# Placement of the normalised-activation double buffer inside the shared SBUF arena

A Trainium2 kernel in raw Bass, reviewed for correctness before it was run.

## The reference

~~~python
import jax, jax.numpy as jnp
from jax import lax
import numpy as np
D_MODEL = 1024
BATCH = 1
SEQ = 1024
DEPTH = 2
DEC_BATCH = 8
DEC_SEQ = 1
PAST_LEN = 4096
PAGE_SIZE = 128
N_A_LAYERS = DEPTH // 2
N_B_LAYERS = DEPTH - N_A_LAYERS
HEAD_DIM = 64
A_GROUPS = ((128, 1), (512, 4), (2048, 16))
N_GROUPS = len(A_GROUPS)
A_HEADS = D_MODEL // (2 * HEAD_DIM)
B_HEADS = D_MODEL // HEAD_DIM
B_KV_HEADS = 2
B_WINDOW = 128
D_FF = 2816
CONV_W = 3
ROPE_THETA = 10000.0
EPS = 1e-6
BLOCK = 128
kernel_name = "yoco_dilated_swa_sink_convffn_step"
def rms_norm(x, g):
    xf = x.astype(jnp.float32)
    y = xf * lax.rsqrt(jnp.mean(xf * xf, axis=-1, keepdims=True) + EPS)
    return (y * g.astype(jnp.float32)).astype(x.dtype)
def rope(x, pos):
    half = HEAD_DIM // 2
    inv_freq = ROPE_THETA ** (-jnp.arange(half, dtype=jnp.float32) / half)
    ang = pos.astype(jnp.float32)[:, None] * inv_freq[None, :]
    cos = jnp.cos(ang)[:, None, :]
    sin = jnp.sin(ang)[:, None, :]
    xf = x.astype(jnp.float32)
    x1, x2 = xf[..., :half], xf[..., half:]
    return jnp.concatenate([x1 * cos - x2 * sin, x2 * cos + x1 * sin], axis=-1).astype(x.dtype)
def softmax_lse(s):
    m = jnp.max(s, axis=-1, keepdims=True)
    e = jnp.exp(s - m)
    den = jnp.sum(e, axis=-1, keepdims=True)
    return e / den, (m + jnp.log(den))[..., 0]
def banded_attention(q, k, v, max_dist):
    n, L, H, hd = q.shape
    kvh = k.shape[2]
    rep = H // kvh
    blk = min(BLOCK, L)
    nb = -(-L // blk)
    pad = nb * blk - L
    qb = jnp.pad(q, ((0, 0), (0, pad), (0, 0), (0, 0))).reshape(n, nb, blk, kvh, rep, hd)
    span = max_dist + blk
    idx = jnp.arange(nb)[:, None] * blk + jnp.arange(span)[None, :]
    kpad = ((0, 0), (max_dist, pad), (0, 0), (0, 0))
    kb = jnp.pad(k, kpad)[:, idx]
    vb = jnp.pad(v, kpad)[:, idx]
    kpos = idx - max_dist
    qpos = jnp.arange(nb)[:, None] * blk + jnp.arange(blk)[None, :]
    dist = qpos[:, :, None] - kpos[:, None, :]
    valid = (dist >= 0) & (dist <= max_dist) & (kpos[:, None, :] >= 0)
    s = jnp.einsum('nbqgrd,nbkgd->nbgrqk', qb, kb).astype(jnp.float32) * (hd ** -0.5)
    s = jnp.where(valid[None, :, None, None], s, -jnp.inf)
    p, lse = softmax_lse(s)
    o = jnp.einsum('nbgrqk,nbkgd->nbqgrd', p.astype(v.dtype), vb)
    o = o.reshape(n, nb * blk, H, hd)[:, :L]
    lse = lse.transpose(0, 1, 4, 2, 3).reshape(n, nb * blk, H)[:, :L]
    return o, lse
def dilated_attention_prompt(q, k, v, window, dil):
    n, S, H, hd = q.shape
    L = S // dil
    def split(t):
        return t.reshape(n, L, dil, H, hd).transpose(0, 2, 1, 3, 4).reshape(n * dil, L, H, hd)
    o, lse = banded_attention(split(q), split(k), split(v), window // dil)
    o = o.reshape(n, dil, L, H, hd).transpose(0, 2, 1, 3, 4).reshape(n, S, H, hd)
    lse = lse.reshape(n, dil, L, H).transpose(0, 2, 1, 3).reshape(n, S, H)
    return o, lse
def dilated_attention_sample(q, k_new, v_new, kv_cache, window, dil):
    n, T, H, hd = q.shape
    wb = kv_cache.shape[2]
    kc = jnp.concatenate([kv_cache[:, 0].astype(k_new.dtype), k_new], axis=1)
    vc = jnp.concatenate([kv_cache[:, 1].astype(v_new.dtype), v_new], axis=1)
    m = jnp.arange(window // dil + 1)
    idx = wb + jnp.arange(T)[:, None] - m[None, :] * dil
    valid = idx >= 0
    idxc = jnp.maximum(idx, 0)
    kg = kc[:, idxc]
    vg = vc[:, idxc]
    s = jnp.einsum('nthd,ntmhd->nthm', q, kg).astype(jnp.float32) * (hd ** -0.5)
    s = jnp.where(valid[None, :, None, :], s, -jnp.inf)
    p, lse = softmax_lse(s)
    o = jnp.einsum('nthm,ntmhd->nthd', p.astype(vc.dtype), vg)
    new_cache = jnp.stack([kc[:, T:], vc[:, T:]], axis=1)
    return o, lse, new_cache
def a_mixer(hn, pos, caches, w_in, q_g, k_g, w_out):
    n, T, _ = hn.shape
    qkv = (hn @ w_in).reshape(n, T, 3, N_GROUPS, A_HEADS, HEAD_DIM)
    outs, lses, rows = [], [], []
    for g, (window, dil) in enumerate(A_GROUPS):
        q = rope(rms_norm(qkv[:, :, 0, g], q_g[g]), pos)
        k = rope(rms_norm(qkv[:, :, 1, g], k_g[g]), pos)
        v = qkv[:, :, 2, g]
        if caches is None:
            o, lse = dilated_attention_prompt(q, k, v, window, dil)
            keep = min(window, T)
            new = jnp.stack([k[:, T - keep:], v[:, T - keep:]], axis=1)
        else:
            o, lse, new = dilated_attention_sample(q, k, v, caches[g], window, dil)
        outs.append(o)
        lses.append(lse)
        rows.append(new)
    wts = jax.nn.softmax(jnp.stack(lses, axis=0), axis=0)
    o = jnp.einsum('gnthd,gnth->nthd', jnp.stack(outs, axis=0), wts.astype(outs[0].dtype))
    return o.reshape(n, T, A_HEADS * HEAD_DIM) @ w_out, rows
def shared_kv(h, pos, kv_norm_g, w_kv, k_norm_g):
    n, T, _ = h.shape
    kv = (rms_norm(h, kv_norm_g) @ w_kv).reshape(n, T, 2, B_KV_HEADS, HEAD_DIM)
    k = rope(rms_norm(kv[:, :, 0], k_norm_g), pos)
    return k, kv[:, :, 1]
def b_attention_sample(q, kc, vc, pos):
    n, T, H, hd = q.shape
    K = kc.shape[1]
    kpos = PAST_LEN + T - K + jnp.arange(K)
    dist = pos[:, None] - kpos[None, :]
    valid = (dist >= 0) & (dist < B_WINDOW)
    qg = q.reshape(n, T, B_KV_HEADS, H // B_KV_HEADS, hd)
    s = jnp.einsum('ntgrd,nkgd->ntgrk', qg, kc).astype(jnp.float32) * (hd ** -0.5)
    s = jnp.where(valid[None, :, None, None, :], s, -jnp.inf)
    p, lse = softmax_lse(s)
    o = jnp.einsum('ntgrk,nkgd->ntgrd', p.astype(vc.dtype), vc)
    return o.reshape(n, T, H, hd), lse.reshape(n, T, H)
def conv_ffn(hn, conv_state, w_up, conv_w, conv_b, w_down):
    T = hn.shape[1]
    u = hn @ w_up
    uc = jnp.concatenate([conv_state.astype(u.dtype), u], axis=1)
    c = sum((conv_w[j] * uc[:, j:j + T] for j in range(CONV_W)), conv_b)
    gate, val = jnp.split(c, 2, axis=-1)
    return (jax.nn.silu(gate) * val) @ w_down, uc[:, T:]
def trunk(x, sample, a_caches, b_cache, conv_state, attn_norm_g, ffn_norm_g, a_w_in, a_q_norm_g,
          a_k_norm_g, a_w_out, b_kv_norm_g, b_w_kv, b_k_norm_g, b_w_q, b_q_norm_g, b_sinks, b_w_out,
          ffn_w_up, ffn_conv_w, ffn_conv_b, ffn_w_down):
    n, T, _ = x.shape
    pos = (PAST_LEN if sample else 0) + jnp.arange(T)
    h = x
    new_a = [[] for _ in A_GROUPS]
    new_conv = []
    k_sh = v_sh = new_b = None
    for layer in range(DEPTH):
        hn = rms_norm(h, attn_norm_g[layer])
        if layer < N_A_LAYERS:
            caches = [c[layer] for c in a_caches] if sample else None
            mix, rows = a_mixer(hn, pos, caches, a_w_in[layer], a_q_norm_g[layer],
                                a_k_norm_g[layer], a_w_out[layer])
            for g in range(N_GROUPS):
                new_a[g].append(rows[g])
        else:
            if layer == N_A_LAYERS:
                k_sh, v_sh = shared_kv(h, pos, b_kv_norm_g, b_w_kv, b_k_norm_g)
                if sample:
                    k_sh = jnp.concatenate([b_cache[:, 0].astype(k_sh.dtype), k_sh], axis=1)
                    v_sh = jnp.concatenate([b_cache[:, 1].astype(v_sh.dtype), v_sh], axis=1)
                    new_b = jnp.stack([k_sh[:, T:], v_sh[:, T:]], axis=1)
                else:
                    keep = min(B_WINDOW, T)
                    new_b = jnp.stack([k_sh[:, T - keep:], v_sh[:, T - keep:]], axis=1)
            j = layer - N_A_LAYERS
            q = (hn @ b_w_q[j]).reshape(n, T, B_HEADS, HEAD_DIM)
            q = rope(rms_norm(q, b_q_norm_g[j]), pos)
            if sample:
                o, lse = b_attention_sample(q, k_sh, v_sh, pos)
            else:
                o, lse = banded_attention(q, k_sh, v_sh, B_WINDOW - 1)
            o = o * jax.nn.sigmoid(lse - b_sinks[j].astype(jnp.float32))[..., None].astype(o.dtype)
            mix = o.reshape(n, T, B_HEADS * HEAD_DIM) @ b_w_out[j]
        h = h + mix
        cs = conv_state[layer] if sample else jnp.zeros((n, CONV_W - 1, 2 * D_FF), h.dtype)
        f, ncs = conv_ffn(rms_norm(h, ffn_norm_g[layer]), cs, ffn_w_up[layer], ffn_conv_w[layer],
                          ffn_conv_b[layer], ffn_w_down[layer])
        h = h + f
        new_conv.append(ncs)
    a_out = [jnp.stack(r, axis=0) for r in new_a]
    return h, a_out, new_b, jnp.stack(new_conv, axis=0)
def setup_inputs(seed: int = 0) -> dict:
    key = jax.random.key(seed)
    ks = iter(jax.random.split(key, 40))
    def nrm(shape, scale):
        return scale * jax.random.normal(next(ks), shape, jnp.float32)
    def gain(shape):
        return 1.0 + 0.05 * jax.random.normal(next(ks), shape, jnp.float32)
    def a_cache(window):
        return nrm((N_A_LAYERS, DEC_BATCH, 2, min(window, PAST_LEN), A_HEADS, HEAD_DIM), 1.0)
    tap_bias = (jnp.arange(CONV_W) == CONV_W - 1).astype(jnp.float32)[None, :, None]
    return {
        "x_prompt": nrm((BATCH, SEQ, D_MODEL), 1.0),
        "x_sample": nrm((DEC_BATCH, DEC_SEQ, D_MODEL), 1.0),
        "cache_a_kv_w128": a_cache(A_GROUPS[0][0]),
        "cache_a_kv_w512": a_cache(A_GROUPS[1][0]),
        "cache_a_kv_w2048": a_cache(A_GROUPS[2][0]),
        "cache_b_kv": nrm((DEC_BATCH, 2, min(B_WINDOW, PAST_LEN), B_KV_HEADS, HEAD_DIM), 1.0),
        "state_ffn_conv": nrm((DEPTH, DEC_BATCH, CONV_W - 1, 2 * D_FF), 1.0),
        "attn_norm_g": gain((DEPTH, D_MODEL)),
        "ffn_norm_g": gain((DEPTH, D_MODEL)),
        "a_w_in": nrm((N_A_LAYERS, D_MODEL, 3 * N_GROUPS * A_HEADS * HEAD_DIM), D_MODEL ** -0.5),
        "a_q_norm_g": gain((N_A_LAYERS, N_GROUPS, HEAD_DIM)),
        "a_k_norm_g": gain((N_A_LAYERS, N_GROUPS, HEAD_DIM)),
        "a_w_out": nrm((N_A_LAYERS, A_HEADS * HEAD_DIM, D_MODEL), (A_HEADS * HEAD_DIM) ** -0.5),
        "b_kv_norm_g": gain((D_MODEL,)),
        "b_w_kv": nrm((D_MODEL, 2 * B_KV_HEADS * HEAD_DIM), D_MODEL ** -0.5),
        "b_k_norm_g": gain((HEAD_DIM,)),
        "b_w_q": nrm((N_B_LAYERS, D_MODEL, B_HEADS * HEAD_DIM), D_MODEL ** -0.5),
        "b_q_norm_g": gain((N_B_LAYERS, HEAD_DIM)),
        "b_sinks": nrm((N_B_LAYERS, B_HEADS), 1.0),
        "b_w_out": nrm((N_B_LAYERS, B_HEADS * HEAD_DIM, D_MODEL), (B_HEADS * HEAD_DIM) ** -0.5),
        "ffn_w_up": nrm((DEPTH, D_MODEL, 2 * D_FF), D_MODEL ** -0.5),
        "ffn_conv_w": nrm((DEPTH, CONV_W, 2 * D_FF), 0.3) + tap_bias,
        "ffn_conv_b": nrm((DEPTH, 2 * D_FF), 0.02),
        "ffn_w_down": nrm((DEPTH, D_FF, D_MODEL), D_FF ** -0.5),
    }
def reference(x_prompt, x_sample, cache_a_kv_w128, cache_a_kv_w512, cache_a_kv_w2048, cache_b_kv,
              state_ffn_conv, attn_norm_g, ffn_norm_g, a_w_in, a_q_norm_g, a_k_norm_g, a_w_out,
              b_kv_norm_g, b_w_kv, b_k_norm_g, b_w_q, b_q_norm_g, b_sinks, b_w_out,
              ffn_w_up, ffn_conv_w, ffn_conv_b, ffn_w_down):
    weights = (attn_norm_g, ffn_norm_g, a_w_in, a_q_norm_g, a_k_norm_g, a_w_out, b_kv_norm_g,
               b_w_kv, b_k_norm_g, b_w_q, b_q_norm_g, b_sinks, b_w_out,
               ffn_w_up, ffn_conv_w, ffn_conv_b, ffn_w_down)
    y_prompt, a_p, b_p, conv_p = trunk(x_prompt, False, None, None, None, *weights)
    y_sample, a_s, b_s, conv_s = trunk(
        x_sample, True, (cache_a_kv_w128, cache_a_kv_w512, cache_a_kv_w2048),
        cache_b_kv, state_ffn_conv, *weights)
    return (y_prompt, y_sample, a_p[0], a_s[0], a_p[1], a_s[1], a_p[2], a_s[2], b_p, b_s, conv_p, conv_s)
_drawn_inputs = setup_inputs
def setup_inputs(seed=0):
    import zlib
    import numpy as np
    out = dict(_drawn_inputs(seed))
    spreads = {}
    factors = {'a_q_norm_g': 7.068, 'b_q_norm_g': 8.0, 'b_sinks': 7.785}
    for name, (base, spread) in spreads.items():
        noise = np.random.default_rng([zlib.crc32(name.encode()), seed]).standard_normal(out[name].shape)
        drawn = base * np.exp(spread * noise) if base else spread * noise
        out[name] = __import__('jax').numpy.asarray(drawn.astype(out[name].dtype))
    for name, factor in factors.items():
        out[name] = (out[name] * factor).astype(out[name].dtype)
    return out
~~~

## The kernel before

This version failed with a data race:

~~~text
RaceCondition: Single-core race (core 0)
WRITE(arena) without proper synchronization with prior op READ(arena) which is DVE instruction #1068, but this WRITE is only synchronized with DVE instructions through #1067.
Prior Instruction I-4150 : DVE TensorCopy wait:S[stored1]>=288 out=[dt.float32@arena_set+4128:[[10800, 128], [1, 344]]] in=[dt.float32@arena_set:[[10800, 128], [1, 344]]]  update:S[chunk_out]++1
Current Instruction I-4155 : DVE TensorScalarPtr out=[dt.float32@arena_set:[[10800, 128], [1, 1032]]] in=[dt.float32@hT_set:[[8256, 128], [1, 1032]], dt.float32@norm_g_set+24:[[40, 128], [1, 1]], dt.float32@rinv_set:[[1032, 128], [1, 1032]]] op0=AluOpType.mult reverse0=False op1=AluOpType.mult reverse1=False apply_transpose=False is_tensor_scalar_addr=False is_scalar_tensor_tensor=True is_tensor_tensor_scan=False negate_second_output=False  update:S[n_x]++1
~~~

Parts that the change does not touch are left out, as marked.

~~~python
from contextlib import ExitStack
import numpy as np
import concourse.bass as bass
from concourse import mybir
F32 = mybir.dt.float32
F32R = mybir.dt.float32r
BF16 = mybir.dt.bfloat16
ALU = mybir.AluOpType
ACT = mybir.ActivationFunctionType
AX_X = mybir.AxisListType.X
P = 128
D = 1024
KC = D // P
SEQ = 1024
NS = 8
T = SEQ + NS
NT = 3
TH = T // NT
HD = 64
DFF = 2816
FC = DFF // P
PAST = 4096
GROUPS = ((128, 1), (512, 4), (2048, 16))
NG = len(GROUPS)
A_PAIRS = 4
B_CHUNKS = 8
EPS = 1e-6
SCALE = HD ** -0.5
MASKED = -1e30
RING = 3
BODY = 6
A_CHUNKS = 36
NTILE = SEQ // P
U_QKV = RING
U_AOUT = U_QKV + A_CHUNKS
U_FFN0 = U_AOUT + 4
FFN_TURNS = FC // 2
FFN_UNITS = 6 * FFN_TURNS
U_KV = U_FFN0 + FFN_UNITS
U_BQ = U_KV + 2
U_BOUT = U_BQ + B_CHUNKS
U_FFN1 = U_BOUT + 8
U_END = U_FFN1 + FFN_UNITS
C_ID, C_ONES, C_BLK, C_ROT, C_E64, C_E128 = 0, 128, 256, 384, 512, 520
C_MQ, C_MK = 528, 1040
C_COS, C_SIN = 1552, 1552 + T
C_END = C_SIN + T
CUR, PREV_A, BOTH, PREV_B = range(4)
# ... lines 49 to 102 left out
def build(nc, a, outs):
    with ExitStack() as ctx:
        def sb(name, shape, dt=F32):
            return ctx.enter_context(nc.sbuf_tensor(name, shape, dt))
        def sem(name):
            return ctx.enter_context(nc.semaphore(name))
# ... lines 109 to 134 left out
        ARENA = 10800
        arena = sb("arena", [P, ARENA])
        acc = ctx.enter_context(nc.psum_tensor("acc", [P, 6, 512], F32))
        aux = ctx.enter_context(nc.psum_tensor("aux", [P, 2, 512], F32))
# ... lines 139 to 141 left out
        rot = cst[:, C_ROT:C_ROT + P]
        def carve(*sizes):
            at, views = 0, []
            for s in sizes:
# ... lines 146 to 149 left out
        scratch = nc.dram_tensor("scratch", [46, P, T], F32).ap()
# ... lines 151 to 222 left out
                self.o_norm = sem(f"{p}_o_norm")
                self.o_hi = sem(f"{p}_o_hi")
                self.o_go = sem(f"{p}_o_go")
                self.seen = sem(f"{p}_seen")
                self.o_lo = sem(f"{p}_o_lo")
        SA, SB = Attn("a"), Attn("b")
        class Sample:
            def __init__(self, p):
                self.cols = sem(f"{p}_cols")
                self.cache = [sem(f"{p}_cache{i}") for i in range(4)]
                self.prep = sem(f"{p}_prep")
                self.moved = sem(f"{p}_moved")
                self.kt = sem(f"{p}_kt")
                self.scored = sem(f"{p}_scored")
                self.step = sem(f"{p}_step")
                self.act = sem(f"{p}_act")
                self.pe = sem(f"{p}_pe")
                self.out = sem(f"{p}_out")
                self.fin = sem(f"{p}_fin")
        ZA, ZB = Sample("sa"), Sample("sb")
        MA, MB = Mixer(NG), Mixer(1)
        PV0 = {id(MA): 0, id(MB): 2 * len(MB.batches)}
        def unit_at(u0, m=0, i=0):
            assert m % RING == 0
            if m:
                return u0 % RING, u0 + m * i, u0 // RING + (m // RING) * i
            return u0 % RING, u0, u0 // RING
        def load(sp, src, u0, m=0, i=0):
            slot, u, _ = unit_at(u0, m, i)
            sp.wait_ge(lo_ready, u - RING + 1)
            sp.dma_start(w_raw[:, slot, :].rearrange("p (k n) -> p k n", n=src.shape[-1]), src) \
                .then_inc(w_landed[slot], 16)
        def split_hi(act, u0, m=0, i=0):
            slot, u, use = unit_at(u0, m, i)
            act.wait_ge(w_landed[slot], 16 * use)
            act.wait_ge(w_used, u - RING + 1)
            act.copy(w_hi[:, slot, :], w_raw[:, slot, :]).then_inc(hi_ready, 1)
        def split_ahead(act, u0, m=0, i=0):
            if m or u0 + 2 < U_END:
                split_hi(act, u0 + 2, m, i)
        def split_lo(pool, u0, m=0, i=0):
            slot, u, _ = unit_at(u0, m, i)
            pool.wait_ge(hi_ready, u + 1)
            pool.tensor_tensor(w_lo[:, slot, :], w_raw[:, slot, :], w_hi[:, slot, :].bitcast(F32),
                               ALU.subtract).then_inc(lo_ready, 1)
        def units_pool(pool, u0, u1):
            loops = (u1 - u0) // RING
            with pool.Fori(0, loops) as i:
                for e in range(RING):
                    split_lo(pool, u0 + e, RING, i)
            for u in range(u0 + RING * loops, u1):
                split_lo(pool, u)
        def product(pe, out, whi, wlo, ahi, alo, first, last):
            pe.matmul(out, whi, ahi, start=first, stop=False)
            pe.matmul(out, whi, alo, start=False, stop=False)
            return pe.matmul(out, wlo, ahi, start=False, stop=last)
        def normed_product(pe, slot, n):
            w1 = w_hi[:, slot, :].rearrange("p (k n) -> p k n", n=P)
            w2 = w_lo[:, slot, :].rearrange("p (k n) -> p k n", n=P)
            for j in range(KC):
                pe.wait_ge(n_lo, 8 * n + j + 1)
                for t in range(NT):
                    mm = product(pe, acc_set(0)[:, t, :], w1[:, j, :], w2[:, j, :],
                                 xh[:, j, TH * t:TH * t + TH], xl[:, j, TH * t:TH * t + TH], j == 0, j == KC - 1)
                    if j == KC - 1:
                        yield mm
        def thirds(x):
            return x.rearrange("p (t n) -> p t n", n=TH)
        def acc_set(n):
            return acc[:, 3 * (n % 2):3 * (n % 2) + 3, 0:TH]
        def wcols(w, c, width=P):
            return w.rearrange("(k p) (c n) -> p k c n", p=P, n=width)[:, :, c, :]
        w_in = a["a_w_in"].rearrange("l k n -> (l k) n")
        w_aout = a["a_w_out"].rearrange("l k n -> (l k) n")
        w_q = a["b_w_q"].rearrange("l k n -> (l k) n")
        w_bout = a["b_w_out"].rearrange("l k n -> (l k) n")
        xs = carve(1024, 1024, 512, 512, 1024, 1024)
        x_stage, cw_stage, st_stage = xs[0:2], xs[2:4], xs[4:6]
        y_stage = xs[0:2]
        xp = a["x_prompt"].rearrange("b s d -> (b s) d")
        xsm = a["x_sample"].rearrange("b s d -> (b s) d")
        def rows_in_sp(sp):
            sp.dma_start(cst[:], a["consts"][:, 0:528]).then_inc(ident_in, 16)
            for n in range(NTILE + 1):
                if n >= 2:
                    sp.wait_ge(x_turned, n - 1)
                if n < NTILE:
                    sp.dma_start(x_stage[n % 2], xp[P * n:P * n + P, :]).then_inc(x_in[n % 2], 16)
                else:
                    sp.dma_start(x_stage[n % 2][0:NS], xsm).then_inc(x_in[n % 2], 16)
                if n == 1:
                    for u in range(U_QKV, U_QKV + 3):
                        load(sp, wcols(w_in, u - U_QKV), u)
        def tables_sp(sp):
            gains = [a["attn_norm_g"][0], a["ffn_norm_g"][0], a["b_kv_norm_g"], a["attn_norm_g"][1],
                     a["ffn_norm_g"][1]]
            for n, g in enumerate(gains):
                sp.dma_start(norm_rows[KC * n:KC * n + KC, :], g.rearrange("(k p) -> k p", p=P)).then_inc(tab_in, 16)
            sp.wait_ge(gain_rows_set, 1)
            for half in (0, HD):
                for c0, n, g in [(4 * e, 4, a["a_q_norm_g"][0, e]) for e in range(NG)] + \
                        [(12 + 4 * e, 4, a["a_k_norm_g"][0, e]) for e in range(NG)] + \
                        [(36, 1, a["b_k_norm_g"]), (38, 8, a["b_q_norm_g"][0])]:
                    sp.dma_start(head_rows[c0:c0 + n, half:half + HD],
                                 g.unsqueeze(0).to_broadcast([n, HD])).then_inc(tab_in, 16)
            sp.dma_start(sink_rows, a["b_sinks"][0].rearrange("(c h) -> c h", h=2)).then_inc(tab_in, 16)
            sp.dma_start(sink_col[:], a["b_sinks"][0].unsqueeze(1).to_broadcast([16, NS]).unsqueeze(2)) \
                .then_inc(const_in, 16)
            sp.dma_start(rope[:], a["consts"][:, C_COS:C_END].rearrange("p (a t) -> p a t", a=2)) \
                .then_inc(const_in, 16)
            m_raw = f_stage
            sp.dma_start(m_raw, a["consts"][:, C_MQ:C_COS]).then_inc(const_in, 16)
            for l in range(2):
                for t in range(3):
                    sp.dma_start(cw_stage[l][0:2 * FC, P * t:P * t + P],
                                 a["ffn_conv_w"][l, t].rearrange("(c f) -> c f", f=P)).then_inc(tab_in, 16)
                sp.dma_start(cw_stage[l][0:2 * FC, 3 * P:4 * P],
                             a["ffn_conv_b"][l].rearrange("(c f) -> c f", f=P)).then_inc(tab_in, 16)
                for t in range(2):
                    sp.dma_start(st_stage[l][2 * FC * t:2 * FC * (t + 1), :].rearrange("c (s f) -> c s f", f=P),
                                 a["state_ffn_conv"][l, :, t, :].rearrange("s (c f) -> c s f", f=P)) \
                        .then_inc(tab_in, 16)
        CONSTS_IN = 16 * 3
        TABLES_IN = 16 * (5 + 16 + 1 + 2 * 6)
        f_stage = arena[:, 6144:7168]
        head_rows, norm_rows = arena[0:46, 7168:7296], arena[0:5 * KC, 7296:7424]
        sink_rows = arena[0:B_CHUNKS, 7424:7426]
        def rows_in_pe(pe):
            pe.wait_ge(ident_in, 16)
            for n in range(NTILE + 1):
                pe.wait_ge(x_in[n % 2], 16 * (n // 2 + 1))
                if n >= 3:
                    pe.wait_ge(h_set, 2 * (n - 3) + 2)
                rows = P if n < NTILE else NS
                for c in range(KC):
                    mm = pe.transpose(acc[:, (2 * n + c // 4) % 6, P * (c % 4):P * (c % 4) + rows],
                                      x_stage[n % 2][0:rows, P * c:P * c + P], ident[0:rows, 0:rows])
                mm.then_inc(x_turned, 1)
            pe.wait_ge(tab_in, TABLES_IN)
            pe.transpose(aux[:, 1, 0:46], head_rows, ident[0:46, 0:46])
            pe.transpose(aux[:, 1, 64:64 + 5 * KC], norm_rows, ident[0:5 * KC, 0:5 * KC])
            pe.transpose(aux[0:2, 1, 128:128 + B_CHUNKS], sink_rows, ident[0:B_CHUNKS, 0:B_CHUNKS]) \
                .then_inc(gains_turned, 1)
            pe.wait_ge(gains_set, 3)
            for l in range(2):
                if l:
                    pe.wait_ge(tab_set, 2)
                for t in range(4):
                    mm = pe.transpose(aux[:, 0, 2 * FC * t:2 * FC * (t + 1)], cw_stage[l][0:2 * FC, P * t:P * t + P],
                                      ident[0:2 * FC, 0:2 * FC])
                mm.then_inc(tab_turned, 1)
                for half in range(2):
                    pe.wait_ge(tab_set, 3 * l + half) if l or half else None
                    for s in range(4):
                        q = 4 * half + s
                        mm = pe.transpose(aux[:, 1, 4 * FC * s:4 * FC * (s + 1)],
                                          st_stage[l][0:4 * FC, P * q:P * q + P], ident[0:4 * FC, 0:4 * FC])
                    mm.then_inc(tab_turned, 1)
                    pe.wait_ge(tab_set, 3 * l + half + 2)
        def rows_in_dve(v):
            v.memset(head_rows, 1.0).then_inc(gain_rows_set, 1)
            for n in range(NTILE + 1):
                v.wait_ge(x_turned, n + 1)
                rows = P if n < NTILE else NS
                for b in range(2):
                    v.tensor_copy(hT[:, 4 * b:4 * b + 4, P * n:P * n + rows],
                                  acc[:, (2 * n + b) % 6, :].rearrange("p (c n) -> p c n", n=P)[:, :, 0:rows]) \
                        .then_inc(h_set, 1)
            v.wait_ge(gains_turned, 1)
            v.tensor_copy(head_g[:], aux[:, 1, 0:46]).then_inc(gains_set, 1)
            v.tensor_copy(norm_g[:].rearrange("p n k -> p (n k)"), aux[:, 1, 64:64 + 5 * KC]).then_inc(gains_set, 1)
            v.tensor_copy(sink[:], aux[0:2, 1, 128:128 + B_CHUNKS]).then_inc(gains_set, 1)
            for l in range(2):
                v.wait_ge(tab_turned, 3 * l + 1)
                v.tensor_copy(cw[:, l, :, :], aux[:, 0, 0:8 * FC].rearrange("p (t c) -> p t c", t=4)).then_inc(tab_set, 1)
                for half in range(2):
                    v.wait_ge(tab_turned, 3 * l + half + 2)
                    v.tensor_copy(st_T[:, l, 4 * half:4 * half + 4, :],
                                  aux[:, 1, 0:16 * FC].rearrange("p (s c) -> p s c", s=4)) \
                        .then_inc(tab_set, 1)
        def consts_dve(v):
            v.memset(eps[:], EPS).then_inc(const_set, 1)
            v.memset(sel_den[:], 0.0).then_inc(const_set, 1)
            v.wait_ge(ident_in, 16)
            v.wait_ge(const_in, CONSTS_IN)
            v.tensor_copy(masks[:].rearrange("p a m n -> p (a m n)"), f_stage).then_inc(const_set, 1)
            v.tensor_copy(ident_b[:], ident).then_inc(const_set, 1)
            for h in range(2):
                v.tensor_scalar(sel[:, h, :], ones[0:2, :], cst[0:2, C_ID + h:C_ID + h + 1], None, ALU.mult) \
                    .then_inc(const_set, 1)
            v.wait_ge(gains_set, 3)
            v.tensor_scalar(sink8[:], sink[:], 1.0 / SCALE, None, ALU.mult).then_inc(const_set, 1)
            v.wait_ge(const_set, 7)
            for h in range(2):
                half = HD * (1 - h)
                v.tensor_copy(sel_den[:, h, half:half + HD], sel[:, h, half:half + HD].bitcast(F32)) \
                    .then_inc(const_set, 1)
            v.wait_ge(const_set, 9)
            v.tensor_scalar(sink_col[:], sink_col[:], 1.0 / SCALE, None, ALU.mult).then_inc(const_set, 1)
        CONSTS_SET = 10
        xf_n = carve(T, T)
        sq_n0, sq_n1, sq_sum = carve(7000, T, T, T)[1:]
        sq_n = [sq_n0, sq_n1]
        STAT = {0: 0, 1: 1, 2: 2, 4: 3}
        def square_act(act, n, k, ready):
            ready(act)
            if k > 1:
                act.wait_ge(n_add, 7 * STAT[n] + k - 2)
            act.activation(sq_sum if k == 0 else sq_n[k % 2], hT[:, k, :], ACT.Square).then_inc(n_sq, 1)
        def square_dve(v, n, k):
            v.wait_ge(n_sq, 8 * STAT[n] + k + 1)
            if k:
                v.wait_ge(n_add, 7 * STAT[n] + k - 1)
                v.tensor_tensor(sq_sum, sq_sum, sq_n[k % 2], ALU.add).then_inc(n_add, 1)
        def norm_act(act, n):
            if n in STAT:
                act.wait_ge(n_mm, STAT[n] + 1)
                act.activation(thirds(rinv[:]), acc_set(0), ACT.Ln, bias=eps[:], scale=1.0 / D).then_inc(n_stat, 1)
                act.wait_ge(n_stat, 2 * STAT[n] + 1)
                act.activation(rinv[:], rinv[:], ACT.Exp, scale=-0.5).then_inc(n_stat, 1)
            for k in range(KC):
                act.wait_ge(n_x, 8 * n + k + 1)
                act.copy(xh[:, k, :], xf_n[k % 2]).then_inc(n_hi, 1)
        def norm_pe(pe, n):
            pe.wait_ge(n_add, 7 * STAT[n] + 7)
            for t in range(NT):
                mm = pe.matmul(acc_set(0)[:, t, :], ones, sq_sum[:, TH * t:TH * t + TH], start=True, stop=True)
            mm.then_inc(n_mm, 1)
        def norm_dve(v, n):
            if n in STAT:
                v.wait_ge(n_stat, 2 * STAT[n] + 2)
            def lo(k):
                v.wait_ge(n_hi, 8 * n + k + 1)
                v.tensor_tensor(xl[:, k, :], xf_n[k % 2], xh[:, k, :].bitcast(F32), ALU.subtract).then_inc(n_lo, 1)
            for k in range(KC):
                if k >= 2:
                    lo(k - 2)
                    v.wait_ge(n_lo, 8 * n + k - 1)
                v.scalar_tensor_tensor(xf_n[k % 2], hT[:, k, :], norm_g[:, n, k:k + 1], rinv[:],
                                       ALU.mult, ALU.mult).then_inc(n_x, 1)
            lo(KC - 2)
            lo(KC - 1)
        CH = 2
        CH_B = CH + A_CHUNKS
        Q_B = 24
        qg, sq_p, rr, ob0, ob1, t1b, t2b, lnb = carve(T, T, T, T, T, 2 * TH, 2 * TH, 2 * TH)
        outb = [ob0, ob1]
        def third(x, t):
            return x[:, TH * t:TH * t + TH]
        def counts_pe(pe):
            pe.sem_inc(w_used, RING)
            pe.sem_inc(third_full, 2 * CH)
        def counts_act(act):
            act.sem_inc(hi_ready, RING)
            act.sem_inc(acc_evac, 3 * CH)
        def proj_normed(pe, c, u0, n):
            pe.wait_ge(lo_ready, u0 + 1)
            pe.wait_ge(acc_evac, 3 * c - 3)
            for t, mm in enumerate(normed_product(pe, u0 % RING, n)):
                mm.then_inc(w_used if t == NT - 1 else third_full, 1)
        def proj_main(pe, c, k, u0, m, i, t):
            slot, u, _ = unit_at(u0, m, i)
            if t == 0:
                pe.wait_ge(lo_ready, u + 1)
                pe.wait_ge(acc_evac, 3 * c - 3)
            w1 = w_hi[:, slot, :].rearrange("p (k n) -> p k n", n=P)
            w2 = w_lo[:, slot, :].rearrange("p (k n) -> p k n", n=P)
            for j in range(KC):
                mm = product(pe, acc_set(k)[:, t, :], w1[:, j, :], w2[:, j, :], third(xh[:, j, :], t),
                             third(xl[:, j, :], t), j == 0, j == KC - 1)
            mm.then_inc(w_used if t == NT - 1 else third_full, 1)
        def proj_aux(pe, c, q, t):
            pe.wait_ge(acc_evac, 3 * c + t + 1)
            pe.wait_ge(ln_done, 3 * q + t)
            pe.matmul(aux[:, 0, 0:TH], blk, third(sq_p, t), start=True, stop=True).then_inc(ssq_ready, 1)
            pe.wait_ge(rot_used, 3 * q + t)
            pe.matmul(aux[:, 1, 0:TH], rot, third(qg, t), start=True, stop=True).then_inc(rot_ready, 1)
        def proj_evac(act, c, k, u0, m, i, t, gain):
            _, u, _ = unit_at(u0, m, i)
            if t < NT - 1:
                act.wait_ge(third_full, 2 * c + t + 1)
            else:
                act.wait_ge(w_used, u + 1)
            act.wait_ge(chunk_out, 3 * c + t - 2)
            if gain is not None:
                act.activation(third(sq_p, t), acc_set(k)[:, t, :], ACT.Square)
                act.activation(third(qg, t), acc_set(k)[:, t, :], ACT.Copy, scale=gain).then_inc(acc_evac, 1)
            else:
                act.copy(third(qg, t), acc_set(k)[:, t, :]).then_inc(acc_evac, 1)
        def proj_stat(act, q, t):
            s = third(lnb, t % 2)
            act.wait_ge(ssq_ready, 3 * q + t + 1)
            act.wait_ge(r_ready, 3 * q + t)
            act.activation(s, aux[:, 0, 0:TH], ACT.Ln, bias=eps[:], scale=1.0 / HD).then_inc(ln_done, 1)
            act.wait_ge(ln_done, 3 * q + t + 1)
            act.activation(third(rr, t), s, ACT.Exp, scale=-0.5).then_inc(r_ready, 1)
        def proj_dve(v, c, k, q, t):
            v.wait_ge(acc_evac, 3 * c + t + 1)
            if t == 0:
                v.wait_ge(stored[k], 8 * (c - k) - 16)
            if q is None:
                v.tensor_copy(third(outb[k], t), third(qg, t)).then_inc(chunk_out, 1)
                return
            s1, s2 = third(t1b, t % 2), third(t2b, t % 2)
            v.wait_ge(chunk_out, 3 * c + t)
            v.tensor_tensor(s1, third(qg, t), third(rope[:, 0, :], t), ALU.mult).then_inc(qk_step, 1)
            v.wait_ge(rot_ready, 3 * q + t + 1)
            v.tensor_tensor(s2, aux[:, 1, 0:TH], third(rope[:, 1, :], t), ALU.mult).then_inc(rot_used, 1)
            v.wait_ge(qk_step, 2 * (3 * q + t) + 1)
            v.wait_ge(rot_used, 3 * q + t + 1)
            v.tensor_tensor(s1, s1, s2, ALU.add).then_inc(qk_step, 1)
            v.wait_ge(qk_step, 2 * (3 * q + t) + 2)
            v.wait_ge(r_ready, 3 * q + t + 1)
            v.tensor_tensor(third(outb[k], t), s1, third(rr, t), ALU.mult).then_inc(chunk_out, 1)
        def proj_a(eng, first, main, aux_of, aux_first):
            def step(one, other):
                for f in (other, one) if aux_first else (one, other):
                    f()
            first()
            with eng.Fori(0, 3) as i:
                for e in range(BODY):
                    for t in range(NT):
                        step(lambda: main(e + 1, BODY, i, t), lambda: aux_of(e, BODY, i, t))
            for n in range(3 * BODY + 1, A_CHUNKS):
                for t in range(NT):
                    step(lambda: main(n, 0, 0, t), lambda: aux_of(n - 1, 0, 0, t) if n <= 24 else None)
        def proj_a_pe(pe):
            proj_a(pe, lambda: proj_normed(pe, CH, U_QKV, 0),
                   lambda n, m, i, t: proj_main(pe, CH + n + m * i, n % 2, U_QKV + n, m, i, t),
                   lambda n, m, i, t: proj_aux(pe, CH + n + m * i, n + m * i, t), False)
        def proj_a_act(act):
            def main(n, m, i, t):
                if t == 0:
                    split_ahead(act, U_QKV + n, m, i)
                gain = None if m == 0 and n >= 24 else head_g[:, bass.ds(n + m * i, 1)] if m else head_g[:, n:n + 1]
                proj_evac(act, CH + n + m * i, n % 2, U_QKV + n, m, i, t, gain)
            proj_a(act, lambda: [main(0, 0, 0, t) for t in range(NT)], main, lambda n, m, i, t: proj_stat(act, n + m * i, t), True)
        def proj_a_dve(v):
            with v.Fori(0, 24 // BODY) as i:
                for e in range(BODY):
                    for t in range(NT):
                        proj_dve(v, CH + e + BODY * i, e % 2, e + BODY * i, t)
            with v.Fori(0, 12 // BODY) as i:
                for e in range(BODY):
                    for t in range(NT):
                        proj_dve(v, CH + 24 + e + BODY * i, e % 2, None, t)
        def store_chunk(sp, c, k, to):
            sp.wait_ge(chunk_out, 3 * c + 3)
            sp.dma_start(to, outb[k]).then_inc(stored[k], 16)
        def proj_a_sp(sp):
            with sp.Fori(0, A_CHUNKS // BODY - 1) as i:
                for e in range(BODY):
                    load(sp, wcols(w_in, e + 3 + BODY * i), U_QKV + 3 + e, BODY, i)
                    store_chunk(sp, CH + e + BODY * i, e % 2, scratch[e + BODY * i])
            for n in range(A_CHUNKS - BODY, A_CHUNKS):
                if n + 3 < A_CHUNKS:
                    load(sp, wcols(w_in, n + 3), U_QKV + n + 3)
                else:
                    load(sp, wcols(w_aout, n + 3 - A_CHUNKS, 2 * P), U_QKV + n + 3)
                store_chunk(sp, CH + n, n % 2, scratch[n])
        def proj_b_pe(pe):
            norm_pe(pe, 2)
            proj_normed(pe, CH_B, U_KV, 2)
            for t in range(NT):
                proj_main(pe, CH_B + 1, 1, U_KV + 1, 0, 0, t)
                proj_aux(pe, CH_B, Q_B, t)
            proj_normed(pe, CH_B + 2, U_BQ, 3)
            for n in range(1, B_CHUNKS):
                for t in range(NT):
                    proj_main(pe, CH_B + 2 + n, n % 2, U_BQ + n, 0, 0, t)
                    proj_aux(pe, CH_B + 1 + n, Q_B + n, t)
            for t in range(NT):
                proj_aux(pe, CH_B + 1 + B_CHUNKS, Q_B + B_CHUNKS, t)
        def proj_b_act(act):
            split_ahead(act, U_KV)
            for t in range(NT):
                proj_evac(act, CH_B, 0, U_KV, 0, 0, t, head_g[:, 36:37])
            split_ahead(act, U_KV + 1)
            for t in range(NT):
                proj_stat(act, Q_B, t)
                proj_evac(act, CH_B + 1, 1, U_KV + 1, 0, 0, t, None)
            act.wait_ge(w_used, U_BQ)
            norm_act(act, 3)
            for n in range(B_CHUNKS):
                split_ahead(act, U_BQ + n)
                for t in range(NT):
                    if n:
                        proj_stat(act, Q_B + n, t)
                    proj_evac(act, CH_B + 2 + n, n % 2, U_BQ + n, 0, 0, t, head_g[:, 38 + n:39 + n])
            for t in range(NT):
                proj_stat(act, Q_B + B_CHUNKS, t)
        def proj_b_dve(v):
            for t in range(NT):
                proj_dve(v, CH_B, 0, Q_B, t)
            for t in range(NT):
                proj_dve(v, CH_B + 1, 1, None, t)
            norm_dve(v, 3)
            for n in range(B_CHUNKS):
                for t in range(NT):
                    proj_dve(v, CH_B + 2 + n, n % 2, Q_B + 1 + n, t)
        def proj_b_sp(sp):
# ... lines 624 to 629 left out
        ADDED = {"a": 0, 0: KC, "b": KC + KC * FFN_TURNS, 1: 2 * KC + KC * FFN_TURNS}
# ... lines 631 to 686 left out
        U1 = T + 2
        ug, uv, cg, cv, ebuf, fbuf, tail_sb = carve(U1, U1, T, T, T, T, 640)
        GATE, VAL = 0, 1
        u_ext, c_out = [ug, uv], [cg, cv]
        UPS = 4 * FFN_TURNS
        CONV_STEPS = 4
        TURN_STEPS = 4 * CONV_STEPS
        LAST = FFN_TURNS - 1
# ... lines 695 to 863 left out
        TAILS = 1 + NS
# ... lines 865 to 867 left out
        CACHE_PIECES = (A_PAIRS, B_CHUNKS, 2 * FFN_TURNS + 1)
        ROW = 8 * HD
# ... lines 870 to 898 left out
        EXPORTS = [(0, 7, 1), (1, 4, 4), (2, 0, 4), (2, 4, 4)]
        class Buffers:
            def __init__(self, M):
                if M.ng > 1:
                    vt, pt, self.mrow, bm, self.stg, self.o_raw = carve(
                        24 * 192, 3 * 512, SEQ, 2 * M.cols, 4 * 512, SEQ)
                    self.q = [[x[:, 4 + g, 0:SEQ].bitcast(F32) for x in (xh, xl)] for g in range(NG)]
# ... lines 906 to 908 left out
                else:
                    q0, q1, k0, k1, vt, pt, self.mrow, bm, self.o_raw, self.e_row = carve(
                        SEQ, SEQ, SEQ, SEQ, 8 * 192, 3 * 512, SEQ, 2 * M.cols, SEQ, SEQ)
                    self.q, self.k, self.v = [q0, q1], [k0, k1], [f_hi[:, 0, 0:SEQ].bitcast(F32)]
# ... lines 913 to 922 left out
        BUF = {id(M): Buffers(M) for M in (MA, MB)}
# ... lines 924 to 1055 left out
        def attn_pool(pool, M, S, it):
            B = BUF[id(M)]
# ... lines 1058 to 1066 left out
        def clear_dve(v_, M, S):
            B = BUF[id(M)]
# ... lines 1069 to 1072 left out
        def attn_dve(v_, M, S, it):
# ... lines 1074 to 1091 left out
            NR = M.ng + (M.ng == 1)
# ... lines 1093 to 1115 left out
        def attn_a_sp(sp, i):
            B, S, M = BUF[id(MA)], SA, MA
# ... lines 1118 to 1139 left out
        PAIRS_KV = B_CHUNKS // 2
# ... lines 1141 to 1154 left out
        CROW = A_PAIRS * P
        s_ring, s_kt, s_kvn, s_stc, s_all, s_pT, s_cols, s_qb, s_prod, s_dg, s_D, s_red, s_of = carve(
            4 * 1024, 2 * 512, 24 * P, 192, 387, 192, 36 * NS, 192, 96, 192, 192, 8, 32)
        s_ring = s_ring.rearrange("p (r a n) -> p r a n", r=4, a=2)
        s_cols = s_cols.rearrange("p (c s) -> p c s", s=NS)
        s_qb = s_qb.rearrange("p (c s h) -> p c s h", s=NS, h=2)
        STEPS_A = NG * NS // 2
        def sample_a_sp(sp):
# ... lines 1163 to 1167 left out
            for n in range(2 * STEPS_A):
# ... lines 1169 to 1175 left out
                if n == 4:
                    sp.wait_ge(ZA.kt, 6)
                    for w2 in range(2):
                        for g2 in range(NG):
                            W = GROUPS[g2][0]
# ... lines 1181 to 1306 left out
        NH = 2 * B_CHUNKS
        b_k, b_v, b_kt, b_cols, b_qb, b_prod, b_stc, b_all, b_pT, b_dg, b_D, b_kvn, b_red, b_of, b_new, b_rows = carve(
            NS * P, NS * P, NS * P, 10 * NS, P, P, P, 130, P, P, P, 256, 8, 64, 256, 256)
        b_cols = b_cols.rearrange("p (c s) -> p c s", s=NS)
# ... lines 1311 to 1451 left out
        COPIES = sum(CACHE_PIECES) + 1 + 2
# ... lines 1453 to 1581 left out
INPUTS = ["x_prompt", "x_sample", "cache_a_kv_w128", "cache_a_kv_w512", "cache_a_kv_w2048", "cache_b_kv",
# ... lines 1583 to 1585 left out
OUTPUTS = [
# ... lines 1587 to 1593 left out
def kernel(**inputs):
# ... lines 1595 to 1601 left out
    for name, x in arrays.items():
        a[name[3:]] = nc.dram_tensor(name, x.shape, F32, kind="ExternalInput").ap()
    for name, shape in OUTPUTS:
        outs[name] = nc.dram_tensor("out_" + name, shape, F32, kind="ExternalOutput").ap()
# ... lines 1606 to 1609 left out
~~~

## The change

The two-slot buffer `xf_n`, which holds the fp32 normalised rows before they are split into high and low parts, moves from the bottom of the arena to columns 8256 to 10320. The fourth norm shares the third norm's statistics and starts on the Vector engine straight after the V chunk of the shared K/V projection. At the new address it no longer sits on the projection buffers `qg` and `sq_p`, which were still being read. The move adds no semaphore and no SBUF.

~~~diff
--- before.py
+++ after.py
@@ -419,9 +419,9 @@
                     .then_inc(const_set, 1)
             v.wait_ge(const_set, 9)
             v.tensor_scalar(sink_col[:], sink_col[:], 1.0 / SCALE, None, ALU.mult).then_inc(const_set, 1)
         CONSTS_SET = 10
-        xf_n = carve(T, T)
+        xf_n = carve(8 * T, T, T)[1:]
         sq_n0, sq_n1, sq_sum = carve(7000, T, T, T)[1:]
         sq_n = [sq_n0, sq_n1]
         STAT = {0: 0, 1: 1, 2: 2, 4: 3}
         def square_act(act, n, k, ready):
~~~

## The check

The check is the build for the chip, then a run in the instruction-level simulator with its race detector on. The run must end, and the outputs must be finite and agree with the reference within bounds. The ways it can end:

A. it passes
B. a data race: two accesses to the same memory (SBUF, PSUM or DRAM) that nothing orders, a PSUM bank conflict among them
C. a semaphore race: a wait that different increments can meet, or an increment or clear that is not ordered with a wait and can change what the wait sees
D. deadlock or hang: instructions wait on each other for ever, whether the build finds the cycle, the simulator stops, or the run times out
E. NaN or inf turns up in an output or on the way
F. wrong values: finite, but they differ from the reference by more than the check allows
G. a read of memory that was never written or still holds another tile's data, or an access out of bounds
H. the build refuses the kernel: no space, an operand or instruction that the hardware rules do not allow, or a check of the builder such as low-precision accumulation
I. the chip stops the program with an error

## The review, before the run

**The old race.** `xf_n[0]` was arena 0..1032, which is exactly `qg`. In `proj_b_dve` the three V copies read `qg` and `norm_dve(v, 3)` follows at once. Norm 3 is not in `STAT`, so nothing waits before its first write.

The projection carve is five times T plus three times 688, so it ends at 7224. The new slots are 8256..9288 and 9288..10320, inside `ARENA = 10800`. The reported overlap is gone.

**New overlap with the squares, riskiest first.** `sq_n1` is 8032..9064 and `sq_sum` is 9064..10096, so both slots now alias them.
- For norms 0, 1, 2 and 4, the adds end at `n_add` 7·STAT+7, which `norm_pe` waits for.
- PE reads `sq_sum` and raises `n_mm`. ACT waits for `n_mm` and raises `n_stat` twice.
- DVE waits `n_stat, 2 * STAT[n] + 2` before its first `xf_n` write. Every square write, add and matmul read is therefore behind it. DVE's own adds are ordered through PE and ACT.

**Norm 3, with no statistics wait.** Its first writes land on norm 2's `xf_n`.
- The last readers are norm 2's ACT copies and `lo(6)`, `lo(7)`. PE waits `n_lo` up to 24 in `proj_normed(pe, CH_B, U_KV, 2)` before it raises `third_full` or `w_used`.
- ACT then raises `acc_evac`, and `proj_dve(v, CH_B, ...)` waits for it. DVE has therefore acquired all of norm 2.
- The race message fits this. DVE was already synchronised up to the instruction just before the first V copy, through `chunk_out`, ACT and `acc_evac`.

**Squares written over an older `xf_n`.** Norm 2's squares follow FFN work whose PE products required `n_lo` 16. Norm 4's follow Q evacuations that required `n_lo` 32. Both are ordered on ACT.

**Other users of the columns.**
- FFN ends at 6836, sample B at 4890, the input stages at 5120 and the gain rows at 7426. None reaches 8256.
- Sample A ends at 9963. Any use of it in 8256..9963 lies under the squares, which were already ordered before the `xf_n` write.
- Only 10096..10320 is new beyond the squares for the statistic norms. Attention A's `o_raw` and attention B's `e_row` lie there.
- Their values feed the attention output, and so the output-projection matmuls, the residual and the next `n_mm`. DVE's wait on `n_stat` should inherit that order.
- Attention B's writes to `bm`, `o_raw` and `e_row` come after Q chunks, whose PE work required `n_lo` 32.

**Inside a norm.** `lo(k - 2)` followed by `v.wait_ge(n_lo, 8 * n + k - 1)` covers DVE reuse of a slot. `lo` itself waits `n_hi`, which covers ACT's read. Both slots are fully written before they are read.

**`xh` and `xl` in norm 3.** ACT waits `w_used, U_BQ`, so both K/V units have finished before `xh` changes. DVE's `xl` write waits `n_hi`, so it inherits the same order.

**Counts.** No increment or wait changed. `stored[1]` needs 8·38−16 = 288 at chunk 39, matching the trace. `n_x`, `n_hi` and `n_lo` advance eight per norm. PE, ACT and DVE traced through the K/V and first Q chunks show no cycle.

**Numerics, shapes and build.** Values, dtypes, widths and partitions are unchanged. All views start at partition 0, so the three-operand DVE instruction keeps its quadrant.

**Least trust.** The attention bodies are not shown, and the failed run stopped before attention B, sample B, norm 4 and the second FFN. The tail 10096..10320 at the norm 1 and norm 4 boundaries is where a hidden late reader would matter. A separate older race after norm 3 is also possible. Nothing visible supports either.

Chances: A 0.68, B 0.16, C 0.03, D 0.03, E 0.01, F 0.05, G 0.02, H 0.01, I 0.01.

Forecast: A.

## The result

The version passed the check.

## Why

**What failed before.** In `proj_b_dve` the three V copies read `third(qg, t)`, and `norm_dve(v, 3)` follows directly. `qg` and the old `xf_n[0]` were both arena 0..1032. The trace names this pair: a copy that reads arena 0..344, then a `scalar_tensor_tensor` that writes 0..1032 with `norm_g_set+24`, which is n = 3, k = 0.

No wait between the two covers the copy: the `acc_evac` waits of the second and third V copies do not reach it, and no wait stands between the last V copy and the write. Norm 3 has no entry in `STAT`, so the wait under `if n in STAT:` is skipped. The V copies raise `chunk_out`, but DVE does not wait for those increments before the write. DVE was ordered only up to the K chunk: ACT's V evacuation waits `act.wait_ge(chunk_out, 3 * c + t - 2)`, which is 117 at c = 39, t = 2, and DVE then waits for `acc_evac`.

**Why the move removes it.** The projection carve is 5 · 1032 + 3 · 688 = 7224 columns. `carve(8 * T, T, T)[1:]` places the slots at 8256..9288 and 9288..10320, above every projection buffer and below `ARENA = 10800`. The write now needs no order against the V copies. The earlier run failed on this pair and the later one passed with one line changed, so the runs decide it.

**The new neighbours.** `xf_n[0]` now covers parts of `sq_n1` (8032..9064) and `sq_sum` (9064..10096), and `xf_n[1]` covers part of `sq_sum`.
- In norms 0, 1, 2 and 4, `pe.wait_ge(n_add, 7 * STAT[n] + 7)` puts the adds before the matmuls that read `sq_sum`.
- ACT waits for `n_mm`, and DVE waits `v.wait_ge(n_stat, 2 * STAT[n] + 2)` before its first write. For norm 2 the values are 21, 3 and 6.
- That wait already put DVE's reads of `rinv` after ACT's writes. It now also keeps DVE from overwriting `sq_sum` while PE reads it.

**Norm 3 over norm 2's slots.** `pe.wait_ge(n_lo, 8 * n + j + 1)` reaches 24 before the first K third is complete. ACT's `acc_evac` follows that, and DVE waits for it before the V chunk. All of norm 2's reads are therefore ordered before norm 3's first write.

**Small slips that would break it (not run).**
- A base of `4 * T` would put `xf_n[0]` on `ob1`. The V copies have just written it, and `store_chunk` may still be reading it.
- A base of `9 * T` would end at 11352, past the arena.
- Without the `n_stat` wait, DVE could write over `sq_sum` while PE still reads it.

**Not settled.** The attention and output-projection bodies are left out. Attention A's `o_raw` and attention B's `e_row` reach into 10096..10320, beyond the squares. The pass shows that the detector found no unordered access there, but the ordering lines cannot be quoted. A wait on `chunk_out` before norm 3 at the old address might also have worked; it was not run.

## On a chip

No chip run is shown, so whether the old overlap would ever have given wrong data on silicon stays open. The Trainium skill's page "VectorE: DVE Perf Modes" measures stale same-engine read-after-write without a semaphore; the conflict here was a write after a read, which that page does not measure.

## The review in hindsight

The review was right to forecast A. The deciding step was the interval arithmetic: the projection carve "ends at 7224" and the new slots start at 8256. It then checked the new overlap with `sq_n1` and `sq_sum` through `n_add`, `n_mm` and `n_stat`, and treated norm 3 apart because it has no statistics wait.

Two details are loose, neither affecting the result. The phrase "both slots now alias them" is too broad, since `xf_n[1]` at 9288..10320 touches only `sq_sum`. The intent also says `sq_p` was still being read. The trace shows only `qg`, and PE's reads of `sq_p` for the K chunk come before the `rot_ready` increments that DVE had already waited for.

The doubt it placed on 10096..10320 was fair, because the code that uses that tail is left out.

## What to carry to other kernels

When a buffer in a shared arena is moved to escape a race, compute its new interval and list every view that now overlaps it, then find the wait that orders each one. Check separately any phase that skips a wait the other phases perform, as norm 3 skips the `n_stat` wait here. Program order on one engine was not enough for the race detector in the earlier run: a write over an operand that the same engine had read shortly before was reported as a race, and separate memory removed the report in the later run.
